# A change to a kernel

A Trainium2 kernel in raw Bass. Each change is traced through the code before it is run; then its result is given, and at the end why.

## The inputs

From the reference program:

~~~python
D_MODEL = 1024
BATCH = 1
SEQ = 512
DEPTH = 1
D_MIX = D_MODEL
D_A = D_MIX // 2
D_B = D_MIX - D_A
CHUNK = 128
H_A = 4
HD_A = D_A // H_A
H_B = 4
HD_B = D_B // H_B
CONV_W = 31
D_FF = 4 * D_MODEL
IN_COLS = 2 * D_A + 2 * D_B
EPS = 1e-6
HEAD_DIM = 64
DSA_HEADS = 8
DIFF_HEADS = 4
DIFF_DIM = 64
IDX_HEADS = 8
IDX_DIM = 64
TOPK_MAX = 256
D_FF_2 = 4 * D_MODEL
ROPE_THETA = 10000.0
Q_BLOCK = 128
NEG = -1e30
DSA_W = DSA_HEADS * HEAD_DIM
DIFF_W = DIFF_HEADS * 2 * DIFF_DIM
MIX_W = DSA_W + DIFF_W
IN_SIZES = (DSA_W, DSA_W, DSA_W,
            IDX_HEADS * IDX_DIM, IDX_DIM, IDX_HEADS,
            DIFF_W, DIFF_W, DIFF_W)
IN_COLS_2 = int(sum(IN_SIZES))
SPLIT_POINTS = tuple(int(v) for v in np.cumsum(IN_SIZES)[:-1])
f32 = jnp.float32
_drawn_inputs = setup_inputs
def setup_inputs(seed=0):
    out = dict(first_inputs(seed))
    for name, value in second_inputs(seed + 1).items():
        if name != "x":
            out[name + "_2"] = value
    return out
def setup_inputs(seed=0):
    import zlib
    import numpy as np
    out = dict(_drawn_inputs(seed))
    spreads = {}
    factors = {'sgu_ln_g': 9.54,
     'sgu_ln_b': 23.607,
     'conv_ln_b': 3.391,
     'g_post_mix_2': 3.989,
     'g_pre_mlp_2': 12.617,
     'g_post_mlp_2': 45.136,
     'g_diff_sub_2': 12.129,
     'lambda_q1_2': 43.528,
     'lambda_k1_2': 200.0,
     'lambda_q2_2': 2.781,
     'sgu_b': 3.059}
    for name, (base, spread) in spreads.items():
        noise = np.random.default_rng([zlib.crc32(name.encode()), seed]).standard_normal(out[name].shape)
        drawn = base * np.exp(spread * noise) if base else spread * noise
        out[name] = __import__('jax').numpy.asarray(drawn.astype(out[name].dtype))
    for name, factor in factors.items():
        out[name] = (out[name] * factor).astype(out[name].dtype)
    return out
~~~

## The kernel

This version passes the check below. Parts that the changes do not touch are left out, as marked.

~~~python
from contextlib import ExitStack
import math
import numpy as np
import concourse.bass as bass
from concourse import mybir
F32 = mybir.dt.float32
F32R = mybir.dt.float32r
ALU = mybir.AluOpType
ACT = mybir.ActivationFunctionType
P = 128
D = 1024
S = 512
KT = D // P
TB = S // P
FF = 4 * D
FT = FF // P
# ... lines 17 to 22 stand in the diff
DIFF_HEADS = 4
EPS = 1e-6
NEG = -1e30
TAKEN = -3e38
LAM_INIT = 0.8 - 0.6 * math.exp(0.0)
IDX_SCALE = (8 ** -0.5) * (64 ** -0.5)
ATT_SCALE = 64 ** -0.5
SLOTS = 4
WARM_MIDDLE, WARM_END = 4, 1
POOL_TILES = 2
C_GLU = 0
C_V = C_GLU + 8
C_U = C_V + 4
C_OUT1 = C_U + 4
C_FF1 = C_OUT1 + 8
# ... lines 38 to 48 left out
E_V, E_U, E_OUT1 = 8, 12, 16
E_FF1 = E_OUT1 + 16
# ... lines 51 to 54 left out
E_OUT2 = E_QA + 8
E_FF2 = E_OUT2 + 16
DIFF_TILES = DIFF_HEADS * TB
TILES = DIFF_TILES + HEADS * TB
FILL_FROM = 21
# ... lines 60 to 65 stand in the diff
        return range(0)
    doubled = (26, 30, 34, 38)
    first = n - FILL_FROM + sum(d < n for d in doubled)
    return range(first, first + 1 + (n in doubled))
def tile_of(n):
# ... lines 71 to 85 left out
def build(nc, a):
    ctx = ExitStack()
    with ctx:
# ... lines 89 to 91 left out
        def at(name, shape, dt, offset):
            return nc.alloc_sbuf_tensor_at(name, shape, dt, offset=offset)
# ... lines 94 to 97 left out
        def sem(name):
            return ctx.enter_context(nc.semaphore(name))
        x = sb("x", [P, KT, S])
        xh = sb("xh", [P, KT, S], F32R)
        xl = sb("xl", [P, KT, S], F32R)
        raw = [sb(f"raw{i}", [P, 1024]) for i in range(SLOTS)]
        wh = [sb(f"wh{i}", [P, 1024], F32R) for i in range(SLOTS)]
        wl = [sb(f"wl{i}", [P, 1024], F32R) for i in range(SLOTS)]
        uh_at = place[0]
        uh = sb("uh", [P, FH, S], F32R)
        ul_at = place[0]
        ul = sb("ul", [P, FH, S], F32R)
        ident = sb("ident", [P, P])
        ones = sb("ones", [P, P])
        center = sb("center", [P, P])
        mask = sb("mask", [P, S])
        inv = sb("inv", [P, 2])
        eps = sb("eps", [P, 1])
        cols = sb("cols", [P, NCOLS])
        rb = sb("rb", [P, S])
        ss = sb("ss", [P, S])
        sq = [sb(f"sq{i}", [P, S]) for i in range(2)]
# ... lines 120 to 131 left out
        soft = sb("soft", [P, 32])
        diff_gain = sb("diff_gain", [P, 1])
        nlam = sb("nlam", [P, 8])
        behind = place[0]
        half = FH // 2 * S * 4
        ug = at("ug", [P, 4, S], F32, uh_at + half)
        vg = at("vg", [P, TB, 512], F32, uh_at + half + 8192)
        conv_a = at("conv_a", [P, 2, S], F32, ul_at + half)
# ... lines 140 to 145 stand in the diff
        ka = at("ka", [P, 4, S], F32, uh_at)
        qd = at("qd", [P, 4, S], F32, uh_at + 8192)
        kd = at("kd", [P, 4, S], F32, uh_at + 16384)
        qa = at("qa", [P, 4, S], F32, uh_at + 24576)
        va = at("va", [P, TB, 512], F32, ul_at)
        vd = at("vd", [P, TB, 512], F32, ul_at + 8192)
        ropey = at("ropey", [P, 2, 2, S], F32, ul_at + 16384)
        probs4 = at("probs4", [P, 4, S], F32, ul_at + 24576)
# ... lines 154 to 161 left out
        probs6 = at("probs6", [P, S], F32, behind + 14336)
        probs = [probs4[:, i] for i in range(4)] + [probs5[:], probs6[:]]
        pT = [tmp[3], tmb[2]]
        relus = [sq[0], sq[1], tmb[2], tmp[3]]
        kept = [tmb[0], tmb[1], rb, ss]
        assert behind + 16384 <= nc.sbuf_usable_end, (behind + 16384, nc.sbuf_usable_end)
        bank = [ctx.enter_context(nc.psum_tensor(f"bank{i}", [P, S], F32)) for i in range(8)]
        NB = bank[7]
# ... lines 170 to 175 stand in the diff
        raw_loaded = [sem(f"raw_loaded{i}") for i in range(SLOTS)]
        high_ready, split_ready, chunk_done = sem("high_ready"), sem("split_ready"), sem("chunk_done")
        slot_open = sem("slot_open")
        half_high, half_split = sem("half_high"), sem("half_split")
        consts_ready, table_loaded, sguw_masked = sem("consts_ready"), sem("table_loaded"), sem("sguw_masked")
# ... lines 181 to 187 stand in the diff
        centered, cm_ready, head_sq, silu_ready = (
            sem("centered"), sem("cm_ready"), sem("head_sq"), sem("silu_ready"))
        u_ready, v_stats, v_std, v_factor, v_normed, v_gained, v_done = (
            sem("u_ready"), sem("v_stats"), sem("v_std"), sem("v_factor"), sem("v_normed"),
            sem("v_gained"), sem("v_done"))
        mixed, mix_used = sem("mixed"), sem("mix_used")
        mixa_high, mixa_low, mixb_high, mixb_low = (
            sem("mixa_high"), sem("mixa_low"), sem("mixb_high"), sem("mixb_low"))
        square_ready, uh_ready, ul_ready = sem("square_ready"), sem("uh_ready"), sem("ul_ready")
        natural_done, even_out_done = sem("natural_done"), sem("even_out_done")
# ... lines 198 to 211 left out
        def col(name, k, n=1):
            return cols[:, COLS[name] + k:COLS[name] + k + n]
# ... lines 214 to 241 left out
        def _(pool):
# ... lines 243 to 290 left out
            def split_chunk(n):
                pool.wait_ge(raw_loaded[n % SLOTS], 16 * (n // SLOTS + 1))
                pool.wait_ge(chunk_done, n - SLOTS + 1)
                high(n % SLOTS)
                pool.wait_ge(high_ready, n + 1)
                low(n % SLOTS)
            def glu(j):
                pool.wait_ge(sig_ready, j + 1)
                pool.wait_ge(glu_ready, j)
                nc.gpsimd.tensor_tensor(gpad[:, j, PAD:], gpad[:, j, PAD:], tmb[j][:], ALU.mult).then_inc(glu_ready, 1)
            def head_low(h):
# ... lines 302 to 319 stand in the diff
                split_chunk(n)
                if n == C_OUT2 + 3:
                    for h in range(DIFF_HEADS):
                        pool.wait_ge(xh_ready, 3 * KT + h + 1)
                        nc.gpsimd.tensor_tensor(xl[:, 4 + h], kept[h][:], xh[:, 4 + h].bitcast(F32), ALU.subtract
                                                ).then_inc(xl_ready, 1)
            split_rounds(last_round + 1, C_FF2 // SLOTS + 1)
# ... lines 327 to 335 left out
            for j in range(POOL_TILES):
                k = KT - POOL_TILES + j
                nc.gpsimd.tensor_tensor(y[:, k], y[:, k], rb[:], ALU.mult).then_inc(pool_result, 1)
                pool.wait_ge(pool_result, 2 * j + 1)
                nc.gpsimd.tensor_tensor(x[:, k], x[:, k], y[:, k], ALU.add).then_inc(pool_result, 1)
        @block.tensor
        def _(pe):
            mm = nc.tensor.matmul
            def three(out, wh_, wl_, mh, ml, start, stop):
# ... lines 345 to 359 stand in the diff
                    s = (n0 + j) % SLOTS
                    pe.wait_ge(split_ready, n0 + j + 1)
                    for t in range(TB):
                        out = bank[(b0 + t) % 4][:]
                        ts = slice(t * P, t * P + P)
                        if j == 0:
                            pe.wait_ge(evacuated, before + t + 1)
                        for kk in range(2):
                            k = 2 * j + kk
                            ws = slice(kk * 512, kk * 512 + 512)
                            mm(out, xh[:, k, ts], wh[s][:, ws], start=k == 0, stop=False)
                            mm(out, xh[:, k, ts], wl[s][:, ws], start=False, stop=False)
                            last = mm(out, xl[:, k, ts], wh[s][:, ws], start=False, stop=k == 7)
# ... lines 373 to 377 left out
            def several(n0, banks, operand, norm_at, norm, evacuated_before=None, lag=0):
                for turn in range(8 + lag * (len(banks) - 1)):
                    if turn == norm_at:
                        norm()
                    for c, b in enumerate(banks):
                        k = turn - lag * c
                        if not 0 <= k < 8:
                            continue
                        s = (n0 + c) % SLOTS
                        ks = slice(k * P, k * P + P)
                        pe.wait_ge(operand[0], operand[1] + k + 1)
                        if n0 + c == 0 and k == 0:
                            pe.wait_ge(half_split, 1)
                        if k == (4 if n0 + c == 0 else 0):
                            pe.wait_ge(split_ready, n0 + c + 1)
                        if k == 0 and evacuated_before is not None:
                            pe.wait_ge(evacuated, evacuated_before + c + 1)
                        last = three(bank[b][:], wh[s][:, ks], wl[s][:, ks], xh[:, k], xl[:, k], k == 0, k == 7)
                        if k == 7:
                            last.then_inc(chunk_done, 1)
            def norm_sums(i, src, which, ready, count, src2=None, at=0):
                if i >= 1 and at == 0:
                    pe.wait_ge(bc_used, i)
                pe.wait_ge(ready, count)
                for t in range(TB):
                    last = mm(NB[:, at + t:at + t + 1], src[:, t * P:t * P + P], inv[:, which:which + 1],
                              start=True, stop=True)
                if src2 is not None:
                    for t in range(TB):
                        last = mm(NB[:, 4 + t:5 + t], src2[:, t * P:t * P + P], inv[:, which:which + 1],
                                  start=True, stop=True)
                last.then_inc(sums_done, 1)
            def norm_sums_last(i, count):
                pe.wait_ge(bc_used, i)
                pe.wait_ge(sq_added, count - 1)
                pe.wait_ge(sq_ready, count)
                for t in range(TB):
                    mm(NB[:, t:t + 1], ss[:, t * P:t * P + P], inv[:, 0:1], start=True, stop=False)
                    last = mm(NB[:, t:t + 1], sq[1][:, t * P:t * P + P], inv[:, 0:1], start=False, stop=True)
                last.then_inc(sums_done, 1)
            def norm_spread(i):
                pe.wait_ge(diag_ready, i + 1)
                mm(NB[:], ones[:], diag[:].rearrange("p a b -> p (a b)"), start=True, stop=True).then_inc(bc_done, 1)
# ... lines 421 to 428 stand in the diff
                    pe.wait_ge(rows_loaded, 16)
                    pe.wait_ge(sguw_masked, 1)
                    pe.wait_ge(v_done, TB)
                pe.wait_ge(evacuated, E_U + h + 1)
                out = bank[h]
                bias = rows[:, ROW_BS + h * P:ROW_BS + h * P + P].unsqueeze(1).to_broadcast([P, TB, P])
                mm(out[:].rearrange("p (a b) -> p a b", a=TB), ident[:], bias, start=True, stop=False)
                for c in range(TB):
                    last = mm(out[:, c * P:c * P + P], vg[:, c, h * P:h * P + P], sguw[:, h],
                              start=False, stop=c == TB - 1)
                last.then_inc(mixed, 1)
            def keep_warm(turns):
                for _ in range(turns):
                    mm(bank[0][:], ones[:], mask[:], start=True, stop=True)
# ... lines 443 to 451 stand in the diff
                chunk_transposed(n % SLOTS, bank[n % 4][:], xh, xl)
            group_natural(C_V, 0, E_V - 4, between=(lambda: conv_center(0), lambda: norm_sums(1, sq[0], 1, head_sq, 1),
                                                    lambda: norm_spread(1)))
            for m in range(4):
                n = C_U + m
                pe.wait_ge(split_ready, n + 1)
                pe.wait_ge(evacuated, n - 3)
                chunk_transposed(n % SLOTS, bank[m][:], xh, xl)
                if m == 1:
                    conv_center(1)
                if m == 2:
                    norm_sums(2, sq[1], 1, head_sq, 2)
# ... lines 464 to 518 stand in the diff
                            pe.wait_ge(evacuated, r * 4 + (e0 + h * FH + c - 3))
                            chunk_transposed((up0 + c) % SLOTS, bank[c][:], xh, xl)
                    dn0 = up0 + FH
                    for c in range(4):
                        o, kk = divmod(c, 2)
                        pe.wait_ge(split_ready, dn0 + c + 1)
                        if kk == 0 and down0 + 8 * h:
                            pe.wait_ge(down_out, down0 + 8 * h + o - 1)
                        chunk_transposed((dn0 + c) % SLOTS, bank[4 + o][:], uh, ul, tiles0=8 * kk,
                                         operand=(ul_ready, ul0 + h * FH + 8 * kk) if o == 0 else None,
                                         start=kk == 0, stop=kk == 1)
                    with pe.Fori(1, 4) as r:
                        for c in range(4):
                            o, kk = divmod(c, 2)
                            pe.wait_ge(split_ready, r * 4 + (dn0 + c + 1))
                            if kk == 0:
# ... lines 535 to 541 stand in the diff
                chunk_transposed(n % SLOTS, bank[u % 4][:], xh, xl, operand=operand)
            def logits(i0):
                for i in range(i0, i0 + 4):
                    tb, h = 1 + i // HEADS, i % HEADS
                    N = (tb + 1) * P
# ... lines 547 to 567 left out
            for t in range(TB):
                last = nc.tensor.transpose(bank[6][:, t * 32:t * 32 + 32], tmp[3][64:96, t * P:t * P + P],
# ... lines 570 to 579 left out
            def scores(n):
                diff, h, tb = tile_of(n)
                N = (tb + 1) * P
# ... lines 583 to 597 left out
            def turn(n):
# ... lines 599 to 605 left out
                for j in range(tb + 1):
                    last = nc.tensor.transpose(out[:, j * P:j * P + P], probs[2 * (n % 3)][:, j * P:j * P + P], ident[:])
                last.then_inc(turned, 1)
            def values(n):
# ... lines 610 to 625 left out
                for j in range(tb + 1):
                    last = mm(out[:, tb * P:tb * P + P], v[:, j, cs], pT[n % 2][:, j * P:j * P + P],
                              start=j == 0, stop=j == tb)
                last.then_inc(pv_done, 1)
            def out2_part(o, k, slot, out):
                pe.wait_ge(xl_ready, 3 * KT + (k + 4) % 8 + 1)
                ws = slice(k % 4 * 256 + o % 2 * P, k % 4 * 256 + o % 2 * P + P)
                return three(out[:], wh[slot][:, ws], wl[slot][:, ws], xh[:, k], xl[:, k], k % 4 == 0, k % 4 == 3)
            def out2_piece(piece):
# ... lines 635 to 643 left out
                last = out2_part(o, 4 + k, n % SLOTS, bank[(2, 7)[o % 2]])
# ... lines 645 to 676 left out
            def out2(m, ks):
# ... lines 678 to 683 left out
                for o in (2 * m, 2 * m + 1):
                    if m >= 2:
                        pe.wait_ge(evacuated, E_OUT2 + 8 + o - 3)
                    for k in ks:
                        last = out2_part(o, k, n % SLOTS, bank[OUT2_BANKS[o % 4]])
# ... lines 689 to 705 left out
        def _(act):
            A = nc.scalar.activation
# ... lines 708 to 718 left out
            squares = [0]
            def square(src, scale=1.0):
                i = squares[0]
                if i >= 2:
                    act.wait_ge(sq_added, i - 1)
                A(sq[i % 2][:], src, ACT.Square, scale=scale).then_inc(sq_ready, 1)
                squares[0] += 1
# ... lines 726 to 742 left out
            def sigmoid(j):
                act.wait_ge(evacuated, 2 * j + 2)
                A(tmb[j][:], tmp[j][:], ACT.Sigmoid).then_inc(sig_ready, 1)
            def head_in(h):
                act.wait_ge(centered, h + 1)
# ... lines 748 to 758 stand in the diff
                    act.wait_ge(mixb_low, h - 1)
                else:
                    act.wait_ge(glu_ready, h + 3)
                A(tmb[2 + h % 2][:], tmp[2 + h % 2][:], ACT.Silu, scale=col("conv_g", h), bias=col("conv_lb", h)
                  ).then_inc(silu_ready, 1)
                act.wait_ge(silu_ready, h + 1)
                A(uh[:, 4 + h], tmb[2 + h % 2][:], ACT.Copy).then_inc(mixb_high, 1)
            def u_gelu(j):
                act.wait_ge(evacuated, E_U + j + 1)
# ... lines 768 to 787 left out
            for t in range(TB):
                A(vg[:, t], vg[:, t], ACT.Identity, scale=mvs[:, t, 3:4], bias=mvs[:, t, 4:5]).then_inc(v_normed, 1)
            u_gelu(0)
            u_gelu(1)
            head_in(1)
            u_gelu(2)
            norm_sd(2)
            u_gelu(3)
# ... lines 796 to 813 stand in the diff
            act.dma_start(sinr[:], a["sin"]).then_inc(tables_loaded, 16)
            def hidden(e0, u0):
                for h in range(2):
                    with act.Fori(0, FH // 4) as r:
                        for c in range(4):
                            act.wait_ge(evacuated, r * 4 + (e0 + h * FH + c + 1))
                            if u0 or h:
                                act.wait_ge(ul_ready, r * 4 + (u0 + h * FH + c - 3))
                            A(tmb[c][:], tmp[c][:], ACT.Square).then_inc(square_ready, 1)
# ... lines 823 to 853 left out
            def relu(i0):
                for i in range(i0, i0 + 4):
                    N = (2 + i // HEADS) * P
# ... lines 857 to 862 left out
            def natural(dst, n0, before):
                for t in range(TB):
                    if t < 3:
                        act.wait_ge(natural_done, before + t + 1)
                    else:
                        act.wait_ge(chunk_done, n0 + 4)
                    A(dst[:, t], bank[(1 + t) % 4][:], ACT.Copy, scale=rn1[:, t:t + 1]).then_inc(evacuated, 1)
# ... lines 870 to 881 left out
            def exp(n):
                diff, h, tb = tile_of(n)
                N = (tb + 1) * P
# ... lines 885 to 889 left out
            def keep_turned(n):
                diff, h, tb = tile_of(n)
                N = (tb + 1) * P
# ... lines 893 to 976 left out
        def _(dve):
            V = nc.vector
# ... lines 979 to 985 left out
            squares = [0]
            lows = [0]
            def add_square(acc, first):
                i = squares[0]
                dve.wait_ge(sq_ready, i + 1)
                if first:
                    V.tensor_copy(acc[:], sq[i % 2][:]).then_inc(sq_added, 1)
                else:
                    dve.wait_ge(sq_added, i)
                    V.tensor_tensor(acc[:], acc[:], sq[i % 2][:], ALU.add).then_inc(sq_added, 1)
                squares[0] += 1
            def low_part(k, src, gain):
                dve.wait_ge(xh_ready, lows[0] + 1)
                V.scalar_tensor_tensor(out=xl[:, k], in0=src, scalar=gain, in1=xh[:, k].bitcast(F32),
                                       op0=ALU.mult, op1=ALU.subtract).then_inc(xl_ready, 1)
                lows[0] += 1
# ... lines 1002 to 1010 left out
            def norm_diag(i, keep=None, last_squares=False):
                dve.wait_ge(sd_ready, i + 1 if i < 8 else i - 1)
                if i:
                    dve.wait_ge(diag_ready, i)
                if last_squares:
                    squares[0] += 1
                    V.reciprocal(rn[:, 0:TB], sd[:, 0:TB]).then_inc(sq_added, 1)
                    dve.wait_ge(sq_added, squares[0])
                else:
                    link(V.reciprocal(rn[:, 0:TB], sd[:, 0:TB]))
                if keep is not None:
                    link(V.tensor_copy(keep[:], rn[:, 0:TB]))
                spread(i, rn[:, 0:TB])
# ... lines 1024 to 1040 left out
            def value(j):
                dve.wait_ge(chunk_done, C_GLU + 2 * j + 1)
                mul(gpad[:, j, PAD:], bank[(2 * j) % 4][:], rb[:]).then_inc(evacuated, 1)
            def gate(j):
                dve.wait_ge(chunk_done, C_GLU + 2 * j + 2)
                mul(tmp[j][:], bank[(2 * j + 1) % 4][:], rb[:]).then_inc(evacuated, 1)
            def glu(j):
# ... lines 1048 to 1057 stand in the diff
                    acc = conv_acc[i % 2][:]
                    src = gpad[:, j, t:t + S]
# ... lines 1060 to 1068 stand in the diff
                        ins = V.scalar_tensor_tensor(out=out, in0=src, scalar=w, in1=acc, op0=ALU.mult, op1=ALU.add)
                    ins.then_inc(conv_step, 1)
                steps[0] += taps
            def u_scale(j):
                dve.wait_ge(chunk_done, C_U + j + 1)
                dve.wait_ge(evacuated, E_U)
# ... lines 1075 to 1079 left out
            def head_scale(h):
                dve.wait_ge(bc_done, h + 2)
                if h >= 2:
                    dve.wait_ge(silu_ready, h - 1)
                mul(tmp[2 + h % 2][:], cm[:, h % 2], NB[:]).then_inc(bc_used, 1)
            def head_low(h):
                dve.wait_ge(mixb_high, h + 1)
                dve.wait_ge(mixb_low, h)
                V.tensor_tensor(ul[:, 4 + h], tmb[2 + h % 2][:], uh[:, 4 + h].bitcast(F32), ALU.subtract
                                ).then_inc(mixb_low, 1)
# ... lines 1090 to 1101 left out
            def gated(h):
                dve.wait_ge(mixed, h + 1)
                dve.wait_ge(u_ready, h + 1)
                if h >= 2:
                    dve.wait_ge(mixa_low, h - 1)
                mul(tmb[h % 2][:], bank[h][:], ug[:, h]).then_inc(mix_used, 1)
# ... lines 1108 to 1119 stand in the diff
            glu(0)
            conv(3)
            gate(1)
            conv(6)
            value(2)
            conv(7)
            gate(2)
            conv(7)
# ... lines 1128 to 1152 left out
            head_scale(1)
            conv(1)
            gated(0)
            gated(1)
            gated_low(0)
            gated(2)
            gated_low(1)
            gated(3)
# ... lines 1161 to 1206 stand in the diff
                with dve.Fori(0, FH // 4) as r:
                    for c in range(4):
                        dve.wait_ge(chunk_done, r * 4 + (up0 + c + 1))
                        if u0 or h:
                            dve.wait_ge(uh_ready, r * 4 + (u0 + h * FH + c - 3))
                        V.scalar_tensor_tensor(out=tmp[c][:], in0=bank[c][:], scalar=0.0, in1=rb[:], op0=ALU.max,
                                               op1=ALU.mult).then_inc(evacuated, 1)
# ... lines 1214 to 1300 left out
            def index_scores(i0):
                for i in range(i0, i0 + 4):
                    tb, h = 1 + i // HEADS, i % HEADS
                    N = (tb + 1) * P
                    dve.wait_ge(relu_out, i + 1)
                    w = wnat[:, tb, h:h + 1]
                    if h == 0:
                        dve.wait_ge(wnat_ready, 1)
                        ins = V.tensor_scalar(work[:, tb, 0:N], relus[i % 4][:, 0:N], w, None, ALU.mult)
                    else:
                        dve.wait_ge(score_step, i)
                        ins = V.scalar_tensor_tensor(out=work[:, tb, 0:N], in0=relus[i % 4][:, 0:N], scalar=w,
# ... lines 1313 to 1318 left out
            def top(rounds):
                for _ in range(rounds):
                    for q in range(3):
                        N = (q + 2) * P
# ... lines 1323 to 1325 left out
                    for q in range(3):
                        N = (q + 2) * P
# ... lines 1328 to 1353 left out
            def shift(n):
                diff, h, tb = tile_of(n)
                N = (tb + 1) * P
# ... lines 1357 to 1359 left out
                for e in range(2 if diff else 1):
# ... lines 1361 to 1363 left out
                    V.tensor_tensor_reduce(out=probs[slot][:, 0:N], in0=bank[4 + i % 2][:, 0:N], in1=m,
                                           scale=-ATT_SCALE, scalar=3e38, op0=ALU.add, op1=ALU.min,
                                           accum_out=soft[:, slot:slot + 1]).then_inc(shifted, 1)
            def normalise(n):
                diff, h, tb = tile_of(n)
                N = (tb + 1) * P
# ... lines 1370 to 1412 left out
            for c, steps in enumerate(STEPS_AFTER):
# ... lines 1414 to 1426 left out
                if c == 6:
                    dve.wait_ge(top_step, marks[0])
                    for tb in range(1, TB):
                        N = (tb + 1) * P
# ... lines 1431 to 1478 left out
def kernel(**inputs):
# ... lines 1480 to 1485 left out
    def tiles(w, n):
        k, m = w.shape
        return w.reshape(k // P, P, m // n, n).transpose(2, 1, 0, 3).reshape(m // n, P, -1)
    def natural(w):
        return w.reshape(4, 2, P, 512).transpose(0, 2, 1, 3).reshape(4, P, 1024)
    def halves(w):
        return w.reshape(D, 2, 4, 2, 32).transpose(0, 1, 3, 2, 4).reshape(D, 512)
    def down(w):
        return w.reshape(2, 2, 8, P, 8, P).transpose(0, 4, 1, 3, 2, 5).reshape(2, 16, P, 1024)
    def feed_forward(w_up, w_down):
        up, dn = tiles(w_up, P).reshape(2, FH, P, 1024), down(w_down)
        return [up[0], dn[0], up[1], dn[1]]
    w_in, w_out = f["w_in"][0], f["w_out"][0]
    u, v, val, gate = (w_in[:, 512 * i:512 * i + 512] for i in range(4))
    glu = np.stack([tiles(val, P), tiles(gate, P)], axis=1).reshape(8, P, 1024)
    w2 = f["w_in_2"][0]
# ... lines 1502 to 1508 stand in the diff
             tiles(f["w_out_2"][0][512:], 256), tiles(f["w_out_2"][0][:512], 256),
             *feed_forward(f["w_up_2"][0], f["w_down_2"][0])]
    cols = [f["norm1_g"], f["norm2_g"], f["final_g"], f["g_pre_mix_2"], f["g_post_mix_2"], f["g_pre_mlp_2"],
            f["g_post_mlp_2"], f["conv_b"], f["conv_ln_g"], f["conv_ln_b"], f["g_diff_sub_2"]]
    taps = f["conv_w"][0].reshape(TAPS, 4, P).transpose(2, 1, 0).reshape(P, 4 * TAPS)
# ... lines 1514 to 1535 left out
~~~

## The check

Each version is built for the chip and then run in the instruction-level simulator with its race detector on. The run must end, and the outputs must be finite and agree with the reference within bounds. A version can fail by a data race, a semaphore race, a deadlock, NaN or inf, wrong values, a read of memory that it has not written, or a refusal by the build. The simulator fills memory that was never written with NaN and refuses most reads of bytes that still belong to an earlier tile.

## Change 1, to the kernel above

~~~diff
--- before.py
+++ after.py
@@ -17,6 +17,7 @@
 FH = FT // 2
 TAPS = 31
 PAD = TAPS - 1
+POOL_TAPS = 16
 HEADS = 8
 HD = 64
 TOPK = 128
@@ -60,6 +61,7 @@
 SPREAD_AT = {11: 0, 12: 1, 19: 2, 21: 3}
 HIGH_AT = {18: 0, 19: 1, 20: 2, 22: 3}
 OUT2_BANKS = (0, 6, 2, 3)
+X1_BANKS = (4, 5, 6, 3)
 STEPS_AFTER = (2, 1, 1, 1, 1, 1, 1, 1)
 def pieces_at(n):
     if n < FILL_FROM:
@@ -140,6 +142,7 @@
         conv_o = at("conv_o", [P, 2, S], F32, ul_at + half + 4096)
         cm = at("cm", [P, 2, S], F32, ul_at + half + 8192)
         sguw = at("sguw", [P, 4, P], F32, ul_at + half + 12288)
+        conv_p = at("conv_p", [P, S], F32, ul_at + half + 14336)
         rows = at("rows", [P, NROWS], F32, behind)
         gpad = at("gpad", [P, 4, PAD + S], F32, behind + 7296)
         qi = at("qi", [P, 4, S], F32, uh_at)
@@ -170,6 +173,7 @@
         xg_bank = [bank[4], bank[5]]
         sq_bank = [bank[6], bank[3]]
         conv_acc = [bank[5], bank[6]]
+        x1_bank = [bank[i] for i in X1_BANKS]
         x_loaded = [sem(f"x_loaded{k}") for k in range(KT)]
         cols_loaded, rows_loaded, sguw_loaded, tables_loaded = (
             sem("cols_loaded"), sem("rows_loaded"), sem("sguw_loaded"), sem("tables_loaded"))
@@ -181,7 +185,8 @@
         sums_done, sd_ready, diag_ready, bc_done, bc_used = (
             sem("sums_done"), sem("sd_ready"), sem("diag_ready"), sem("bc_done"), sem("bc_used"))
         xh_ready, xl_ready, sq_ready, sq_added = sem("xh_ready"), sem("xl_ready"), sem("sq_ready"), sem("sq_added")
-        xg_ready = sem("xg_ready")
+        xg_ready, x1_ready, part_done, conv_pool = sem("xg_ready"), sem("x1_ready"), sem("part_done"), sem("conv_pool")
+        x1_kept = sem("x1_kept")
         evacuated, down_out = sem("evacuated"), sem("down_out")
         dve_chain = sem("dve_chain")
         sig_ready, glu_ready, conv_step = sem("sig_ready"), sem("glu_ready"), sem("conv_step")
@@ -302,18 +307,34 @@
                 pool.wait_ge(mixb_high, h + 1)
                 nc.gpsimd.tensor_tensor(ul[:, 4 + h], tmb[2 + h % 2][:], uh[:, 4 + h].bitcast(F32), ALU.subtract
                                         ).then_inc(mixb_low, 1)
+            pool_taps = [0]
+            def conv_taps(n):
+                for t in range(pool_taps[0], pool_taps[0] + n):
+                    src, w = gpad[:, 3, t:t + S], col("conv_w", 3 * TAPS + t)
+                    if t == 0:
+                        pool.wait_ge(glu_ready, 4)
+                        ins = nc.gpsimd.tensor_scalar(conv_p[:], src, w, None, ALU.mult)
+                    else:
+                        pool.wait_ge(conv_pool, t)
+                        ins = nc.gpsimd.scalar_tensor_tensor(out=conv_p[:], in0=src, scalar=w, in1=conv_p[:],
+                                                             op0=ALU.mult, op1=ALU.add)
+                    ins.then_inc(conv_pool, 1)
+                pool_taps[0] += n
             def v_shift():
                 for t in range(TB):
                     pool.wait_ge(v_gained, t + 1)
                     nc.gpsimd.tensor_tensor(vg[:, t], vg[:, t], rows[:, ROW_LNB:ROW_LNB + S], ALU.add
                                             ).then_inc(v_done, 1)
-            after_chunk = {C_GLU + 7: lambda: glu(1), C_V + 1: lambda: glu(2), C_U: lambda: glu(3),
-                           C_U + 2: lambda: head_low(0), C_OUT1: v_shift, C_OUT1 + 3: lambda: head_low(1),
-                           C_OUT1 + 7: lambda: head_low(2)}
+            after_chunk = {C_GLU + 7: (lambda: glu(1),), C_V + 1: (lambda: glu(2),), C_U: (lambda: glu(3),),
+                           C_U + 2: (lambda: head_low(0),), C_U + 3: (lambda: conv_taps(2),),
+                           C_OUT1: (v_shift, lambda: conv_taps(2)), C_OUT1 + 1: (lambda: conv_taps(2),),
+                           C_OUT1 + 2: (lambda: conv_taps(2),),
+                           C_OUT1 + 3: (lambda: head_low(1), lambda: conv_taps(POOL_TAPS - 8)),
+                           C_OUT1 + 7: (lambda: head_low(2),)}
             for n in range(SLOTS, C_FF1):
                 split_chunk(n)
-                if n in after_chunk:
-                    after_chunk[n]()
+                for job in after_chunk.get(n, ()):
+                    job()
             last_round = (C_OUT2 + 3) // SLOTS
             split_rounds(C_FF1 // SLOTS, last_round)
             for n in range(last_round * SLOTS, last_round * SLOTS + SLOTS):
@@ -345,15 +366,15 @@
                 mm(out, wh_, mh, start=start, stop=False)
                 mm(out, wh_, ml, start=False, stop=False)
                 return mm(out, wl_, mh, start=False, stop=stop)
-            def chunk_transposed(s, out, mh, ml, operand=None, tiles0=0, start=True, stop=True, halfway=None, at=3):
+            def chunk_transposed(s, out, mh, ml, operand=None, tiles0=0, start=True, stop=True, hooks={}):
                 for k in range(8):
                     if operand is not None:
                         pe.wait_ge(operand[0], operand[1] + k + 1)
                     ks = slice(k * P, k * P + P)
                     last = three(out, wh[s][:, ks], wl[s][:, ks], mh[:, tiles0 + k], ml[:, tiles0 + k],
                                  start and k == 0, stop and k == 7)
-                    if k == at and halfway is not None:
-                        halfway()
+                    if k in hooks:
+                        hooks[k]()
                 last.then_inc(chunk_done, 1)
             def group_natural(n0, b0, before, between=()):
                 for j in range(4):
@@ -421,8 +442,11 @@
             def conv_center(h):
                 if h:
                     pe.wait_ge(cm_ready, h)
-                pe.wait_ge(conv_step, (h + 1) * TAPS)
+                pe.wait_ge(conv_step, (h + 1) * TAPS - (POOL_TAPS if h == 3 else 0))
                 mm(bank[4][:], center[:], conv_a[:, h % 2], start=True, stop=False)
+                if h == 3:
+                    pe.wait_ge(conv_pool, POOL_TAPS)
+                    mm(bank[4][:], center[:], conv_p[:], start=False, stop=False)
                 mm(bank[4][:], center[:], conv_o[:, h % 2], start=False, stop=True).then_inc(centered, 1)
             def mix_tokens(h):
                 if h == 0:
@@ -443,9 +467,9 @@
             pe.wait_ge(consts_ready, 11)
             several(C_GLU, (0, 1), (xl_ready, 0), -1, None, lag=2)
             pe.wait_ge(split_ready, 3)
-            chunk_transposed(2, bank[2][:], xh, xl, halfway=lambda: norm_sums(0, ss, 0, sq_added, KT), at=4)
+            chunk_transposed(2, bank[2][:], xh, xl, hooks={4: lambda: norm_sums(0, ss, 0, sq_added, KT)})
             pe.wait_ge(split_ready, 4)
-            chunk_transposed(3, bank[3][:], xh, xl, halfway=lambda: norm_spread(0), at=1)
+            chunk_transposed(3, bank[3][:], xh, xl, hooks={1: lambda: norm_spread(0)})
             for n in range(C_GLU + 4, C_V):
                 pe.wait_ge(split_ready, n + 1)
                 pe.wait_ge(evacuated, n - 3)
@@ -464,55 +488,80 @@
             norm_spread(2)
             for h in range(4):
                 mix_tokens(h)
-            def out1(side, m, ks):
-                n = C_OUT1 + 4 * side + m
-                pe.wait_ge(split_ready, n + 1)
-                for o in range(2):
-                    out = 2 * m + o
-                    b = (0, 1, 2, 3, 5, 6, 2, 3)[out] if side else out % 4
-                    if ks[0] == 0 and not side and out < 4:
-                        pe.wait_ge(mix_used, out + 1)
-                    elif ks[0] == 0 and side and m == 2:
-                        pe.wait_ge(conv_step, 4 * TAPS)
-                    elif ks[0] == 0:
-                        pe.wait_ge(evacuated, E_OUT1 + (out + 5 if side else out - 3))
-                    for k in ks:
-                        pe.wait_ge((mixa_low, mixb_low)[side], k + 1)
-                        ws = slice(k * 256 + o * P, k * 256 + o * P + P)
-                        last = three(bank[b][:], wh[n % SLOTS][:, ws], wl[n % SLOTS][:, ws],
-                                     uh[:, 4 * side + k], ul[:, 4 * side + k], k == 0, k == 3)
-                if ks[-1] == 3:
+            def out1_first(o):
+                n = C_OUT1 + o // 2
+                if o % 2 == 0:
+                    pe.wait_ge(split_ready, n + 1)
+                if o < 4:
+                    pe.wait_ge(mix_used, o + 1)
+                else:
+                    pe.wait_ge(evacuated, E_OUT1 + o - 3)
+                for k in range(4):
+                    pe.wait_ge(mixa_low, k + 1)
+                    ws = slice(k * 256 + o % 2 * P, k * 256 + o % 2 * P + P)
+                    last = three(bank[o % 4][:], wh[n % SLOTS][:, ws], wl[n % SLOTS][:, ws], uh[:, k], ul[:, k],
+                                 k == 0, k == 3)
+                if o % 2:
                     last.then_inc(chunk_done, 1)
-            for m in range(4):
-                out1(0, m, range(4))
-                if m == 2:
+            def out1_heads(o, ks):
+                for k in ks:
+                    c, i = divmod(3 * o + k, 8)
+                    n = C_OUT1 + 4 + c
+                    pe.wait_ge(split_ready, n + 1)
+                    if k == 0:
+                        pe.wait_ge(evacuated, E_OUT1 + o + 5)
+                    pe.wait_ge(mixb_low, k + 1)
+                    ws = slice(i * P, i * P + P)
+                    last = three(bank[o % 4][:], wh[n % SLOTS][:, ws], wl[n % SLOTS][:, ws],
+                                 uh[:, 4 + k], ul[:, 4 + k], k == 0, k == 2)
+                    if 3 * o + k in (5, 15, 23):
+                        last.then_inc(chunk_done, 1)
+                    elif k == 2:
+                        last.then_inc(part_done, 1)
+            def out1_last(o):
+                n = C_OUT1 + 7
+                if o == 0:
+                    pe.wait_ge(split_ready, n + 1)
+                    pe.wait_ge(mixb_low, 4)
+                if o >= 4:
+                    pe.wait_ge(sq_added, KT + o - 3)
+                ws = slice(o * P, o * P + P)
+                last = three(bank[X1_BANKS[o % 4]][:], wh[n % SLOTS][:, ws], wl[n % SLOTS][:, ws], uh[:, 7], ul[:, 7],
+                             True, True)
+                last.then_inc(chunk_done if o == 7 else part_done, 1)
+            for o in range(8):
+                out1_first(o)
+                if o == 4:
                     conv_center(2)
-            norm_sums(3, sq[0], 1, head_sq, 3)
-            out1(1, 0, range(2))
-            norm_spread(3)
-            out1(1, 1, range(2))
-            out1(1, 0, range(2, 3))
-            out1(1, 1, range(2, 3))
+                if o == 5:
+                    norm_sums(3, sq[0], 1, head_sq, 3)
+                if o == 6:
+                    norm_spread(3)
+            for o in range(4):
+                out1_heads(o, range(2))
             conv_center(3)
-            out1(1, 2, range(3))
+            for o in range(4):
+                out1_heads(o, range(2, 3))
             norm_sums(4, sq[1], 1, head_sq, 4)
+            out1_heads(4, range(3))
             norm_spread(4)
-            for m in range(3):
-                out1(1, m, range(3, 4))
-            out1(1, 3, range(4))
+            for o in range(5, 8):
+                out1_heads(o, range(3))
+            for o in range(8):
+                out1_last(o)
             def feed_forward(c0, e0, down0, xl0, ul0, i, squares, together):
                 for h in range(2):
                     up0 = c0 + 2 * FH * h
                     first = 0
                     if h == 0:
                         first = 1
-                        several(up0, range(together), (xl_ready, xl0), 7, lambda: norm_sums(i, ss, 0, sq_added, squares),
-                                evacuated_before=e0 - 4)
+                        several(up0, range(together), (xl_ready, xl0), -1, None, evacuated_before=e0 - 4)
+                        norms = {1: lambda: norm_sums(i, ss, 0, sq_added, squares), 5: lambda: norm_spread(i)}
                         for c in range(together, 4):
                             pe.wait_ge(split_ready, up0 + c + 1)
                             pe.wait_ge(evacuated, e0 + c - 3)
                             chunk_transposed((up0 + c) % SLOTS, bank[c][:], xh, xl,
-                                             halfway=(lambda: norm_spread(i)) if c == together else None)
+                                             hooks=norms if c == together else {})
                     with pe.Fori(first, FH // 4) as r:
                         for c in range(4):
                             pe.wait_ge(split_ready, r * 4 + (up0 + c + 1))
@@ -535,7 +584,7 @@
                                 pe.wait_ge(down_out, r * 2 + (down0 + 8 * h + o - 1))
                             chunk_transposed((dn0 + c) % SLOTS, bank[4 + o][:], uh, ul, tiles0=8 * kk,
                                              start=kk == 0, stop=kk == 1)
-            feed_forward(C_FF1, E_FF1, 0, KT, 0, 5, 2 * KT, 2)
+            feed_forward(C_FF1, E_FF1, 0, KT, 0, 5, 2 * KT, 3)
             def project(n, u, operand=None):
                 pe.wait_ge(split_ready, n + 1)
                 pe.wait_ge(evacuated, E_P2 + u - 3)
@@ -748,11 +797,8 @@
                 if h >= 2:
                     act.wait_ge(bc_used, h)
                     act.wait_ge(sums_done, h)
+                A(sq[h % 2][:], bank[4][:], ACT.Square).then_inc(head_sq, 1)
                 A(cm[:, h % 2], bank[4][:], ACT.Copy).then_inc(cm_ready, 1)
-                act.wait_ge(cm_ready, h + 1)
-                if h < 2:
-                    act.wait_ge(sq_added, KT)
-                A(sq[h % 2][:], cm[:, h % 2], ACT.Square).then_inc(head_sq, 1)
             def head_out(h):
                 act.wait_ge(bc_used, h + 2)
                 if h >= 2:
@@ -796,18 +842,20 @@
             head_out(1)
             for h in range(4):
                 a_high(h)
+            A(soft[:, 0:1], eps[:], ACT.Sqrt).then_inc(table_loaded, 1)
             head_in(2)
             norm_sd(3)
             head_out(2)
+            A(soft[:, 0:1], eps[:], ACT.Sqrt).then_inc(table_loaded, 1)
             head_in(3)
             norm_sd(4)
             head_out(3)
+            A(soft[:, 0:1], eps[:], ACT.Sqrt).then_inc(table_loaded, 1)
             for k in range(KT):
-                act.wait_ge(evacuated, E_OUT1 + 8 + k + 1)
-                A(xh[:, k], x[:, k], ACT.Copy, scale=col("norm2", k)).then_inc(xh_ready, 1)
-                if k == 0:
-                    act.wait_ge(sums_done, 5)
-                square(x[:, k])
+                act.wait_ge(x1_ready, k + 1)
+                A(xh[:, k], x1_bank[k % 4][:], ACT.Copy, scale=col("norm2", k)).then_inc(xh_ready, 1)
+                A(x[:, k], x1_bank[k % 4][:], ACT.Copy).then_inc(x1_kept, 1)
+                square(x1_bank[k % 4][:])
             norm_sd(5)
             norm_rb(5, rb)
             act.dma_start(cosr[:], a["cos"]).then_inc(tables_loaded, 16)
@@ -1048,10 +1096,12 @@
                 dve.wait_ge(sig_ready, j + 1)
                 mul(gpad[:, j, PAD:], gpad[:, j, PAD:], tmb[j][:]).then_inc(glu_ready, 1)
             steps = [0]
+            DVE_TAPS = [(j, t) for j in range(4) for t in range(POOL_TAPS if j == 3 else 0, TAPS)]
             def conv(taps):
                 for i in range(steps[0], steps[0] + taps):
-                    j, t = divmod(i, TAPS)
-                    if t == 0:
+                    j, t = DVE_TAPS[i]
+                    first = t - (POOL_TAPS if j == 3 else 0)
+                    if first == 0:
                         dve.wait_ge(glu_ready, j + 1)
                     if t == TAPS - 2 and j >= 2:
                         dve.wait_ge(centered, j - 1)
@@ -1060,9 +1110,9 @@
                     w = col("conv_w", j * TAPS + t)
                     if i >= 2:
                         dve.wait_ge(conv_step, i - 1)
-                    if t == 0:
+                    if first == 0:
                         ins = V.tensor_scalar(acc, src, w, col("conv_b", j), ALU.mult, ALU.add)
-                    elif t == 1:
+                    elif first == 1:
                         ins = V.tensor_scalar(acc, src, w, None, ALU.mult)
                     else:
                         out = (conv_o if t % 2 else conv_a)[:, j % 2] if t >= TAPS - 2 else acc
@@ -1108,12 +1158,27 @@
             def gated_low(h):
                 dve.wait_ge(mixa_high, h + 1)
                 V.tensor_tensor(ul[:, h], tmb[h % 2][:], uh[:, h].bitcast(F32), ALU.subtract).then_inc(mixa_low, 1)
-            def out1(k, side):
-                dve.wait_ge(chunk_done, C_OUT1 + 4 * side + k // 2 + 1)
-                if side:
-                    dve.wait_ge(evacuated, E_OUT1 + KT)
-                b = (0, 1, 2, 3, 5, 6, 2, 3)[k] if side else k % 4
-                V.tensor_tensor(x[:, k], bank[b][:], x[:, k], ALU.add).then_inc(evacuated, 1)
+            def out1_first(k):
+                dve.wait_ge(chunk_done, C_OUT1 + k // 2 + 1)
+                V.tensor_tensor(x[:, k], bank[k % 4][:], x[:, k], ALU.add).then_inc(evacuated, 1)
+            def out1_heads(k):
+                if k == 1:
+                    dve.wait_ge(chunk_done, C_OUT1 + 5)
+                elif k == 7:
+                    dve.wait_ge(chunk_done, C_OUT1 + 7)
+                else:
+                    dve.wait_ge(part_done, k + 1 - (k > 1))
+                dve.wait_ge(evacuated, E_OUT1 + KT)
+                V.tensor_tensor(x[:, k], bank[k % 4][:], x[:, k], ALU.add).then_inc(evacuated, 1)
+            def out1_last(k):
+                if k == 7:
+                    dve.wait_ge(chunk_done, C_OUT1 + 8)
+                else:
+                    dve.wait_ge(part_done, 6 + k + 1)
+                if k == 0:
+                    dve.wait_ge(evacuated, E_OUT1 + 2 * KT)
+                out = x1_bank[k % 4][:]
+                V.tensor_tensor(out, out, x[:, k], ALU.add).then_inc(x1_ready, 1)
             value(0)
             gate(0)
             value(1)
@@ -1161,46 +1226,53 @@
             gated_low(2)
             conv(2)
             gated_low(3)
-            out1(0, 0)
+            conv(6)
+            out1_first(0)
+            conv(3)
+            out1_first(1)
+            conv(3)
+            out1_first(2)
+            conv(3)
+            out1_first(3)
+            conv(1)
+            conv(3)
+            out1_first(4)
+            conv(3)
+            out1_first(5)
+            conv(2)
+            norm_diag(3)
+            out1_first(6)
             conv(4)
-            out1(1, 0)
-            conv(4)
-            out1(2, 0)
-            conv(4)
-            out1(3, 0)
-            conv(4)
-            out1(4, 0)
-            conv(5)
-            out1(5, 0)
+            head_scale(2)
+            out1_first(7)
             conv(3)
-            norm_diag(3)
-            out1(6, 0)
-            conv(3)
-            head_scale(2)
-            out1(7, 0)
-            conv(20)
-            assert steps[0] == 4 * TAPS
+            assert steps[0] == 4 * TAPS - POOL_TAPS
+            for k in range(4):
+                out1_heads(k)
             norm_diag(4)
+            out1_heads(4)
             head_scale(3)
+            out1_heads(5)
             head_low(3)
+            out1_heads(6)
+            out1_heads(7)
             def x1_low(k):
-                low_part(k, x[:, k], col("norm2", k))
-            for k in range(4):
-                out1(k, 1)
-            x1_low(0)
-            x1_low(1)
-            add_square(ss, True)
-            out1(4, 1)
-            out1(5, 1)
-            add_square(ss, False)
-            for k in range(2, 6):
+                low_part(k, x1_bank[k % 4][:], col("norm2", k))
+            def x1_square(k):
+                i = squares[0]
+                dve.wait_ge(sq_ready, i + 1)
+                if k == 0:
+                    V.tensor_copy(NB[:], sq[i % 2][:]).then_inc(sq_added, 1)
+                else:
+                    dve.wait_ge(sq_added, i)
+                    V.tensor_tensor(NB[:] if k < KT - 1 else ss[:], sq[i % 2][:], NB[:], ALU.add).then_inc(sq_added, 1)
+                squares[0] += 1
+            out1_last(0)
+            for k in range(KT):
+                if k < KT - 1:
+                    out1_last(k + 1)
                 x1_low(k)
-                add_square(ss, False)
-            out1(6, 1)
-            out1(7, 1)
-            for k in (6, 7):
-                x1_low(k)
-                add_square(ss, False)
+                x1_square(k)
             norm_diag(5)
             dve.wait_ge(bc_used, 6)
             def hidden(h, e0, u0, up0):
@@ -1502,7 +1574,9 @@
     at = np.cumsum([0, 512, 512, 512, 512, 64, 8, 512, 512, 512])
     q_a, k_a, v_a, q_i, k_i, w_i, q_d, k_d, v_d = (w2[:, at[i]:at[i + 1]] for i in range(9))
     idxk = np.concatenate([k_i, w_i, np.zeros((D, P - 72), f32)], axis=1)
-    parts = [glu, natural(v), tiles(u, P), tiles(w_out[:512], 256), tiles(w_out[512:], 256),
+    parts = [glu, natural(v), tiles(u, P), tiles(w_out[:512], 256),
+             w_out[512:896].reshape(3, P, 8, P).transpose(2, 0, 1, 3).reshape(3, 8, P, P).transpose(0, 2, 1, 3).reshape(3, P, -1),
+             w_out[896:].reshape(1, P, -1),
              *feed_forward(f["w_ff1"][0], f["w_ff2"][0]),
              tiles(idxk, P), tiles(halves(q_i), P), tiles(halves(q_d), P), tiles(halves(k_d), P), natural(v_d),
              natural(v_a), tiles(halves(q_a), P), tiles(halves(k_a), P),
~~~

### Trace

1. Hunks in order.
- Constants: POOL_TAPS = 16, X1_BANKS = (4, 5, 6, 3).
- `conv_p`, 2048 bytes, at `ul_at + half + 14336`.
- `x1_bank`, plus semaphores `x1_ready`, `part_done`, `conv_pool`, `x1_kept`.
- Pool: `conv_taps` does taps 0 to 15 of head 3, and jobs become tuples.
- `chunk_transposed` takes `hooks`. `conv_center(3)` adds a matmul of `conv_p`.
- PE: `out1` splits into `out1_first`, `out1_heads`, `out1_last`. `feed_forward` hooks move and `together` becomes 3.
- ACT: `head_in` squares from bank 4 and loses two waits. There are three Sqrt touches of `soft`. x1 is read from PSUM.
- DVE: tap list, evacuations, x1 sums, squares summed in NB.
- Host: `w_out` rows 512 to 895 and 896 on are repacked.

2. Does `conv_p` fit? FH is 16, so `ul` is 32768 bytes and `half` is 16384. `sguw` ends at 12288 + 2048 = 14336, and `conv_p` ends at 16384, the end of `ul`. `ul[:, 4 + h]` stays below `half`. Tap 0 writes all 512 columns before tap 1 reads them, so it fits and is written first.

3. Pool taps: 2+2+2+2+8 = 16. The first waits `glu_ready` 4, and Pool's own `glu(3)` runs at chunk C_U = 12, before chunk 15. Each later tap waits `conv_pool, t`. Operands are in SBUF. The Trainium skill does not say whether GpSimd accepts a scalar_tensor_tensor, so a small build risk stays open.

4. DVE taps: the old tail was 4·4+5+3+3+20 = 47, leaving 77 before it. New: 77+6+3+3+3+1 = 93 = 3·31, when `conv_center(2)` can run; then 3+3+2+4+3 = 15 gives 108 = 124-16, the asserted total. At i = 93, j = 3, t = 16, `first` is 0 and the bias is added once. i = 94 starts the other accumulator. t = 29 and 30 write `conv_o` and `conv_a`. The sum with `conv_p` is complete.

5. Can the first out1 phase deadlock? PE's `out1_first(4)` waits E_OUT1+1, given by DVE's `out1_first(0)`, which needs `chunk_done` 17 from PE's o = 1. `conv_center(2)` needs step 93; DVE's items before it need at most `chunk_done` 18, from o = 3. DVE's `norm_diag(3)` follows k = 5, and PE issues the sums after o = 5. DVE's k = 6 and 7 need `chunk_done` 20, from o = 7, whose bank wait is E_OUT1+4. No cycle appears.

6. Packed chunks: block 3o+k. The first pass over o = 0..3 takes 0,1,3,4,6,7,9,10, then 2,5,8,11. Chunk 20 (blocks 0..7) is last read at 5, chunk 21 (8..15) at 15, chunk 22 at 23; those carry `chunk_done`. `part_done` comes from o = 0,2,3,4,5,6 as 1..6, matching DVE's 1, 2..6; o = 1 and 7 use `chunk_done` 21 and 23. `out1_last` gives 7..13 and then `chunk_done` 24. The host layout puts blocks in the order (o, k), and the last chunk holds o·128 columns. Counts and indices agree.

7. `head_in`: is the removed `sq_added, KT` wait still implied? PE passed `sq_added` 8 in `norm_sums(0)` before `conv_center(0)` raised `centered`. It is. `cm` is now copied after the square. `head_scale` reaches it through `sd_ready`, raised by a later ACT instruction, and the Trainium skill calls ScalarE's queue strict FIFO. PE's reuse of bank 4 waits `cm_ready`, which follows the square.

8. Which accesses precede `out1_last` on banks 4, 5, 6 and 3? Bank 4: ACT's reads for h = 3 precede `norm_sd(4)`, then `diag_ready` 5, which `norm_spread(4)` awaited. Banks 5 and 6: DVE's accumulators ended at `conv_step` 108, awaited in `conv_center(3)`. These three are ordered.

9. Bank 3: PE's `out1_heads(7, range(3))` fills `bank[o % 4]` = bank 3 and raises `chunk_done` to 23. DVE's `out1_heads(7)` then reads it: `V.tensor_tensor(x[:, k], bank[k % 4][:], x[:, k], ALU.add).then_inc(evacuated, 1)`, making `evacuated` E_OUT1+16. PE goes on to `out1_last(3)`, which writes `bank[X1_BANKS[3]]` = bank 3 with start True. Its waits: at o = 0 `split_ready` 24 and `mixb_low` 4, at o >= 4 `sq_added`; for o = 1, 2, 3 none.

10. Could `mixb_low` 4 cover the DVE read? It comes from DVE's `head_low(3)`. The DVE order is `out1_heads(5)`, `head_low(3)`, `out1_heads(6)`, `out1_heads(7)`. The increment comes before the read, so it says nothing of it. `split_ready` 24 comes from Pool's chunk 23, which waits `chunk_done` 20, also too early. PE's last `evacuated` wait, at o = 7, is E_OUT1+12. No path leads from the read to the write, so PE may overwrite bank 3 while DVE reads it. This is a data race and possibly a same-bank collision.

11. Later reads of x1 banks: for each k, ACT copies `xh`, raising `xh_ready`, then reads the same bank for `x` and for the square. DVE's `low_part` waits only `xh_ready` before it reads `x1_bank[k % 4]`. Thus ACT's second and third reads and DVE's read of one bank × quadrant are unordered. The Trainium skill's PSUM page says reads against reads also raise PSUM_COLLISION. This is a second conflict, on every k.

12. Feed-forward: with `together` 3, `several` uses banks 0 to 2 and chunk c = 3 writes bank 3. Its `evacuated` wait, E_FF1, is DVE's count and `xl_ready` 16 follows only ACT's `xh` copy. `norm_sums` sits in hook 1, after k = 0 has written the bank. ACT's keep and square of x1 tile 7 in bank 3 are not awaited: a third race.

13. The x1 sums: at k = 0..3 banks 4, 5, 6, 3 are filled. For o = 4..7 PE waits `sq_added` KT+1..KT+4, which follow ACT's square and DVE's low of the bank's previous tile. NB is free after `head_scale(3)`: ACT's `head_out(3)` awaits its `bc_used` 5 before it raises `mixb_high` 4, which DVE's `head_low(3)` awaits. Those reuses close.

14. Weighing: no certain build refusal, deadlock or wrong index was found. The first fault met is the unordered write of bank 3 by `out1_last(3)` against DVE's evacuation in `out1_heads(7)`, with the ACT/DVE bank conflict just behind. The missing order is independent of timing, so the race detector is expected to report a data race. The remaining doubt is the GpSimd scalar_tensor_tensor at build.

Verdict before the run: it fails with a data race (chance of passing: 4 in 100).

### Result

The version was refused by the build.

~~~text
ValueError: I-318: Engine Pool is invalid for TensorScalarPtr instruction. Must be DVE. A scalar_tensor_tensor runs only on the Vector engine (DVE), and the compiler refuses the program. Use nc.vector.scalar_tensor_tensor
  line 246, in build: @block.gpsimd
  line 337, in _: job()
  line 329, in <lambda>: C_U + 2: (lambda: head_low(0),), C_U + 3: (lambda: conv_taps(2),),
  line 319, in conv_taps: ins = nc.gpsimd.scalar_tensor_tensor(out=conv_p[:], in0=src, scalar=w, in1=conv_p[:],
~~~

## Trying a fix

The build stops on the Pool engine in conv_taps: its scalar_tensor_tensor becomes a TensorScalarPtr instruction, which the message allows only on DVE. Step 3 of the trace left this risk open. The first call is conv_taps(2) after chunk C_U + 3: its tap 0, a tensor_scalar, is issued first and is not named, and tap 1 is the refused one. Taps 1 to 15 share that line. This repair keeps the 16 taps on Pool, so taps 1 to 15 each need a tensor_scalar product and a tensor_tensor add, with a 2048-byte product tile. The bytes of ul[:, 7] serve: head_low(3) writes them only after centered 4, which follows PE's wait on conv_pool. Completion becomes 1 + 2·15 = 31 counts, so that wait must become 2 * POOL_TAPS - 1. No other printed Pool line uses scalar_tensor_tensor.

~~~diff
--- before.py
+++ after.py
@@ -144,4 +144,5 @@
         sguw = at("sguw", [P, 4, P], F32, ul_at + half + 12288)
         conv_p = at("conv_p", [P, S], F32, ul_at + half + 14336)
+        conv_q = at("conv_q", [P, S], F32, ul_at + half - 2048)
         rows = at("rows", [P, NROWS], F32, behind)
         gpad = at("gpad", [P, 4, PAD + S], F32, behind + 7296)
@@ -316,7 +317,8 @@
                         ins = nc.gpsimd.tensor_scalar(conv_p[:], src, w, None, ALU.mult)
                     else:
-                        pool.wait_ge(conv_pool, t)
-                        ins = nc.gpsimd.scalar_tensor_tensor(out=conv_p[:], in0=src, scalar=w, in1=conv_p[:],
-                                                             op0=ALU.mult, op1=ALU.add)
+                        pool.wait_ge(conv_pool, 2 * t - 1)
+                        nc.gpsimd.tensor_scalar(conv_q[:], src, w, None, ALU.mult).then_inc(conv_pool, 1)
+                        pool.wait_ge(conv_pool, 2 * t)
+                        ins = nc.gpsimd.tensor_tensor(conv_p[:], conv_p[:], conv_q[:], ALU.add)
                     ins.then_inc(conv_pool, 1)
                 pool_taps[0] += n
@@ -446,5 +448,5 @@
                 mm(bank[4][:], center[:], conv_a[:, h % 2], start=True, stop=False)
                 if h == 3:
-                    pe.wait_ge(conv_pool, POOL_TAPS)
+                    pe.wait_ge(conv_pool, 2 * POOL_TAPS - 1)
                     mm(bank[4][:], center[:], conv_p[:], start=False, stop=False)
                 mm(bank[4][:], center[:], conv_o[:, h % 2], start=False, stop=True).then_inc(centered, 1)
~~~

Each product waits for the previous add and each add for its product, so conv_q and conv_p are ordered, and PE reads the finished sum at count 31. The build refusal should go. The races of steps 10 and 12 on bank 3 remain: out1_last(3) does not await DVE's out1_heads(7), and the first feed-forward chunk in bank 3 does not await ACT's last reads. The refusal hid them, and a data race is the expected result. Chance of passing: 6 in 100.

The patched version failed with a data race.

~~~text
PsumBankConflict: PSUM bank conflict (core 0): DVE READ(bank3) and the earlier PE WRITE(bank3) both use PSUM bank 3, partitions 0-31, and nothing orders them: the earlier instruction is PE instruction #618 and engine DVE is only synchronized with PE instructions through #606. Two engines may not access one 2048-byte PSUM bank within the same 32-partition quadrant at the same time, reads included and whether or not their bytes overlap (here partitions 0-127 on PE and 0-127 on DVE): the bank is one single-ported RAM per partition and the hardware does not arbitrate. On trn2 the NEFF runs to completion and NRT reports TRAINIUM_NC_ERROR_TYPE_PSUM_COLLISION (NRT_EXEC_COMPLETED_WITH_ERR, code 1004), a colliding read can return corrupted data and a colliding Activation or DVE write is mostly dropped; measured for every pairing of a PE write, an Activation read or write and a DVE read or write in one block, clean across quadrants and across banks. Order the two with a semaphore wait, or put them on different banks. (neuron-cc's scheduler fences such pairs, in a pass concourse does not run; T
~~~

### A second try, on top of the first

The first fault is gone; a hidden one shows. DVE's read of bank 3 in out1_heads(7) is ordered after PE only through #606, while PE write #618 comes twelve matmuls later: four out1_last calls of three, so o = 3. That is step 9 of the trace: no evacuated wait guards this overwrite; the message is cut later. PE must await E_OUT1 + 2 * KT at o = 3. The message also counts two reads as a conflict. After xh_ready, ACT still reads each x1 bank for x and for the square, while x1_low reads it (step 11), and xl_ready 16 lets the feed-forward write bank 3 too soon (step 12). The square is ACT's last read, so one sq_ready wait in x1_low closes both: xl_ready then follows all of ACT's reads.

~~~diff
--- before.py
+++ after.py
@@ -526,4 +526,6 @@
                     pe.wait_ge(split_ready, n + 1)
                     pe.wait_ge(mixb_low, 4)
+                if o == 3:
+                    pe.wait_ge(evacuated, E_OUT1 + 2 * KT)
                 if o >= 4:
                     pe.wait_ge(sq_added, KT + o - 3)
@@ -1260,4 +1262,5 @@
             out1_heads(7)
             def x1_low(k):
+                dve.wait_ge(sq_ready, squares[0] + 1)
                 low_part(k, x1_bank[k % 4][:], col("norm2", k))
             def x1_square(k):
~~~

PE now overwrites bank 3 only after DVE's sixteenth evacuation, which needs no result of out1_last. ACT's square k needs sq_added 7 + k, already reached before x1_low(k), so the new wait closes no cycle. Banks 4, 5 and 6 are ordered by norm_spread(4) and conv_center(3), and their reuse by sq_added. What remains is a conflict or a semaphore count in left-out lines, or a wrong value that the races hid; a pass is more likely than not. Chance of passing: 72 in 100.

The patched version passed the check.

The run confirms that the Pool taps build and that the check finds no unordered pair; the patched version was not run on a chip. The two patches together cure the refusal and the bank conflicts, and keep 16 taps on Pool. The second gives up DVE's low part beside ACT's keep and square of the same tile, an overlap that the bank does not allow. That wait was not tested apart from the one at o = 3. That `ul[:, 7]` is free as scratch rested partly on left-out lines. `x1_kept` is awaited at no printed place.

## Why change 1 failed

The rule that decides the build is in the message: a scalar_tensor_tensor belongs to the Vector engine. Before the change every convolution tap was issued through `V`, and the printed Pool arithmetic was `tensor_tensor`.

The second fault has its own rule: two engines that touch one PSUM bank in the same quadrant need an order between them, and two reads count as well. Before the change each output chunk of `out1` awaited `mix_used`, `conv_step` or `evacuated` before its bank was written again. The finished x1 lay in `x`, in SBUF, so ACT's copy and square and DVE's low part met there and not in a bank. The change put the finished sums in `x1_bank` and took `bank[3]` again in `out1_last(3)` with no such wait.

On a chip. The build refuses this version, so no program exists and nothing reaches a chip.

The trace in hindsight. Step 3 had the deciding call in view and left it as a small build risk, and step 14 ranked that below the races. The printed code gave a hint: every Pool compute call printed from the kernel before the change is a `tensor_tensor`, while scalar_tensor_tensor appears, in the printed lines, only under `V`. A refusal at build precedes any race, so the verdict named the wrong failure.

Steps 9 and 10 hold: once the taps were legal, the run stopped at the write of bank 3 by `out1_last(3)` against DVE's read. The conflicts of steps 11 and 12 were never reported by a run, since one patch closed them together with that one; they follow from the code. Step 13's reuse of the x1 banks by `sq_added` holds, and the patched version passes with those waits unchanged.

To carry over. When work moves to another engine, check each new call's operation against what that engine may run, before any tracing of order, because the build comes first. An operation that the printed code never issued on that engine is a question to settle, not yet a fault: Pool's `tensor_scalar` was new in the printed lines too, and it built, while its scalar_tensor_tensor was refused. The races found still have to be mended, since the refusal only hides them.
